# A change to a kernel

A Trainium2 kernel in raw Bass. Each change is traced through the code before it is run; then its result is given, and at the end why.

## The inputs

From the reference program:

~~~python
D_MODEL = 1024
BATCH = 1
SEQ = 512
DEPTH = 1
D_MIX = D_MODEL
D_S5 = D_MIX // 2
S5_GROUP = 16
N_S5_GROUPS = D_S5 // S5_GROUP
S5_STATE = 64
D_GDN = D_MIX - D_S5
GDN_HEAD_DIM = 128
N_GDN_HEADS = D_GDN // GDN_HEAD_DIM
CONV_WIDTH = 4
CHUNK = 64
D_IN = D_S5 + 4 * D_GDN + 2 * N_GDN_HEADS
N_EXPERT_GROUPS = 4
EXPERTS_PER_GROUP = 8
N_EXPERTS = N_EXPERT_GROUPS * EXPERTS_PER_GROUP
TOP_K_IN_GROUP = 2
D_EXPERT = D_MODEL // 4
N_MOD = 6
EPS = 1e-6
POOL_WIDTH = D_MODEL // 2
POOL_GROUPS = 4
POOL_GROUP_DIM = POOL_WIDTH // POOL_GROUPS
POOL_WINDOWS = (2, 4, 8, 16)
LRU_WIDTH = D_MODEL
LRU_HEADS = 16
LRU_HEAD_DIM = LRU_WIDTH // LRU_HEADS
RG_C = 8.0
IN_COLS = POOL_WIDTH + 2 * LRU_WIDTH + 2 * D_MODEL
N_GROUPS = 4
EXP_PER_GROUP = 4
N_EXP = N_GROUPS * EXP_PER_GROUP
TOP_K = 2
D_EXPERT_2 = D_MODEL // 2
_drawn_inputs = setup_inputs
def setup_inputs(seed=0):
    out = dict(first_inputs(seed))
    for name, value in second_inputs(seed + 1).items():
        if name != "x":
            out[name + "_2"] = value
    return out
def setup_inputs(seed=0):
    import zlib
    import numpy as np
    out = dict(_drawn_inputs(seed))
    spreads = {}
    factors = {'norm1_g': 4.548,
     'norm2_g': 3.514,
     'lam_re': 200.0,
     'lam_im': 3.611,
     'log_step': 3.437,
     's5_b_re': 6.56,
     's5_b_im': 21.31,
     's5_c_re': 4.607,
     's5_c_im': 21.588,
     'w_glu': 4.769,
     'b_glu': 55.818,
     'gdn_norm_g': 5.109,
     'norm1_g_2': 3.65,
     'pool_scale_2': 4.949,
     'conv_b_2': 2.999,
     'rg_b_r_2': 32.185,
     'rg_b_i_2': 8.0,
     'norm2_g_2': 2.743,
     'router_group_b_2': 5.149,
     'router_expert_b_2': 24.968,
     'norm_f_g_2': 22.9}
    for name, (base, spread) in spreads.items():
        noise = np.random.default_rng([zlib.crc32(name.encode()), seed]).standard_normal(out[name].shape)
        drawn = base * np.exp(spread * noise) if base else spread * noise
        out[name] = jnp.asarray(drawn.astype(out[name].dtype))
    for name, factor in factors.items():
        out[name] = (out[name] * factor).astype(out[name].dtype)
    return out
~~~

## The kernel

This version passes the check below. Parts that the changes do not touch are left out, as marked.

~~~python
from contextlib import ExitStack
import concourse.bass as bass
from concourse import mybir
F32 = mybir.dt.float32
I32 = mybir.dt.int32
U32 = mybir.dt.uint32
ALU = mybir.AluOpType
ACT = mybir.ActivationFunctionType
AX = mybir.AxisListType
P = 128
T = 512
NT = T // P
D = 1024
KD = D // P
HALF = 512
# ... lines 16 to 18 left out
CH = 64
# ... lines 20 to 25 left out
COLS = [("c", 8), ("s5_d", 4), ("b_glu", 4), ("conv_w", 48), ("gdn_g", 1), ("lam_re", 16), ("lam_im", 16),
# ... lines 27 to 32 left out
ADA0, NADA = 0, 4
IN0, NIN = 4, 5
# ... lines 35 to 43 left out
RING = 4
SLOT = 4096
UNIT = 6144
NU = 6
# ... lines 48 to 51 left out
class Experts:
    def __init__(self, tag, NE, NG, EG, HV, F, runs, slots, early, later, router, bias, gu, dn, gate, x_rows, y_rows,
# ... lines 54 to 62 left out
        self.base = [P // 4 * tiles.index(x) for x in range(NE)]
# ... lines 64 to 67 left out
        rows = [tiles[4 * i:4 * i + 4] for i in range(self.NP)]
        self.units = [(x, v) for row in rows for x in dict.fromkeys(row) if x < F for v in range(HV)][0:NU]
        self.steps, self.last, self.ups, self.downs = [], [], [], []
# ... lines 71 to 75 left out
        self.last = [0] * len(self.units)
        for row in rows:
            width = width_of(row)
            for v in range(HV):
                pieces = []
                for x in dict.fromkeys(row):
                    n = self.units.index((x, v))
                    self.last[n] = len(self.steps)
                    first = 32 * row.index(x)
# ... lines 85 to 121 left out
        self.eng, self.sem, self.n = eng, sem, 0
# ... lines 123 to 126 left out
    def link(self, ins):
        self.eng.wait_ge(self.sem, self.mark(ins))
# ... lines 129 to 146 left out
def over(ap, k):
    return ap.unsqueeze(2).to_broadcast([ap.shape[0], ap.shape[1], k])
def rows_of(ap, k):
    return ap.unsqueeze(1).to_broadcast([ap.shape[0], k, ap.shape[1]])
class Stream:
    def __init__(self, m, src):
        self.m, self.src, self.stop = m, src, len(src)
    def load(self, sp, lo, hi):
        for n in range(lo, min(hi, self.stop)):
            s, dst = n % RING, self.m.ring[:, n % RING, :]
            if self.src[n] is None:
                continue
            if n >= RING:
                sp.wait_ge(self.m.w_free[s], self.frees(n - RING))
            src = self.src[n]
            if n in LATE:
# ... lines 163 to 168 stand in the diff
        return self.loads(n) // 16
    def wait(self, pe, n):
        pe.wait_ge(self.m.w_ready[n % RING], self.loads(n))
    def free(self, ins, n):
        ins.then_inc(self.m.w_free[n % RING], 1)
    def wait_used(self, eng, n):
        eng.wait_ge(self.m.w_free[n % RING], self.frees(n))
# ... lines 176 to 182 left out
def token_mixer(nc, m, d, s5, g):
    with ExitStack() as ctx:
        sem = lambda name: ctx.enter_context(nc.semaphore(f"s5_{name}"))
        buf = m.spare.rearrange("p (n t) -> p n t", n=4)
        by_time = lambda ap: ap.rearrange("p (j n) -> p n j", j=4)
        ps = m.mix_ps
# ... lines 189 to 191 left out
        to_rows, rows, bu, rotated, x_out, y_mm, gel, to_ch, ch = \
            (sem(n) for n in ("torows", "rows", "bu", "rot", "x", "ymm", "gel", "toch", "ch"))
# ... lines 194 to 204 left out
        sq, length = cos_at.rearrange("p (b n) -> p b n", b=4), cos_at[:, 0:HALF]
# ... lines 206 to 222 left out
        half = [slice(0, CH), slice(CH, P)]
# ... lines 224 to 228 left out
        sqd, ssum, rec, root, lens, normed = (sem(n) for n in ("sqd", "ssum", "rec", "root", "lens", "normed"))
        grows, scores, diff, dec, egr, qd, x1, xi_ps, xi_ev = \
            (sem(n) for n in ("grows", "scores", "diff", "dec", "egr", "qd", "x1", "xips", "xiev"))
        cmr, cx, w_ev, upd, done, zs = (sem(n) for n in ("cmr", "cx", "wev", "upd", "done", "zs"))
# ... lines 233 to 235 left out
        b_rows, g_cols = m.big[0:NADA, 0:HALF], m.big[0:KD, 1536:1664]
        part = m.big[:, 2560:3584].rearrange("p (r n) -> p r n", r=2)
        fold = m.big[:, 3840:3968]
        bin_t = m.big[:, 3968:6016].rearrange("p (i r c) -> p i r c", i=NS5, r=2)
        eye2, by_row = m.big[:, 6016:6080], m.big[:, 6080:6096].rearrange("p (q r) -> p q r", r=4)
        shift, scale = m.big[:, 6096:6104], m.big[:, 6104:6112]
# ... lines 242 to 248 left out
        c_bc = m.mods[:, 3584:3840].rearrange("p (k n) -> p k n", k=KD)
# ... lines 250 to 253 left out
        (STEP, XR, RHO1, TH, K, R, HS, SN, BRE, BIM, DEN, CR, CI, RHO, TURN, T3, T0, T1, T2, T4) = \
            (sc[:, n, :] for n in range(20))
        x_ps, tp = ps[:, 4:6, :], ps[:, 6:8, :]
# ... lines 257 to 264 stand in the diff
        mod_ev, scale2_r, rows_st, shift_in, gate_in = (sem(n) for n in ("modev", "scale2", "rowsst", "shin", "gatein"))
        of_pair = lambda ap: ap.rearrange("p (n h) -> p n h", h=G16)
        by_lag = lambda ap, lags: ap.rearrange("p i (k h) -> p i k h", k=lags)
        def product_of(eng, n):
            if n % 4 == 3:
                m.stream.wait_used(eng, IN0 + n // 4)
# ... lines 271 to 274 left out
        first_slot, second_slot = (m.ring[:, (IN0 + n) % RING, :] for n in (1, 2))
# ... lines 276 to 282 left out
        def block_of(q, a, b):
            w = m.ring[:, (IN0 + q) % RING, :].rearrange("p (k n) -> p k n", k=KD)
            return w[:, 4 * b:4 * b + 4, 2 * a * P:2 * (a + 1) * P]
        def multiplied(eng, q, what):
            if what == "p4":
                m.stream.wait_used(eng, IN0 + q)
# ... lines 289 to 292 left out
        def moved_out(eng, q, what):
            eng.wait_ge(rows, 4 + ((3, "p1"), (4, "p1"), (4, "p5")).index((q, what)) + 1)
        def summed(eng, q, what):
            names = [(3, n) for n in ("t1", "s1", "t2", "s2", "s4", "t4", "s3", "t3")] + [(4, n) for n in ("s1", "s2", "s4", "s3")]
            eng.wait_ge(perm_own, 16 + names.index((q, what)) + 1)
        with nc.Block() as block:
            @block.sync
            def _(sp):
# ... lines 301 to 307 stand in the diff
                m.stream.load(sp, IN0 + RING, LATE[0])
                m.stream.load(sp, LATE[2], LATE[2] + 1)
                multiplied(sp, 4, "p3")
                sp.wait_ge(conv, 12)
                m.stream.load(sp, LATE[1], LATE[1] + 1)
                m.stream.wait_used(sp, IN0 + 4)
                sp.wait_ge(done, 10)
                m.stream.load(sp, LATE[0], LATE[0] + 1)
                m.stream.load(sp, LATE[3], LATE[7])
                m.stream.load(sp, OUT0, OUT0 + 2)
                m.stream.load(sp, LATE[7], LATE[7] + 1)
# ... lines 319 to 329 left out
            def _(pool):
# ... lines 331 to 337 left out
                st.link(pool.memset(fold, 0.0))
                for g in range(4):
                    pool.memset(fold[32 * g:32 * g + 1, :], 1.0).then_inc(fold_ready, 1)
# ... lines 341 to 346 stand in the diff
                st.link(pool.memset(m.upto[:], 1.0))
                st.link(pool.affine_select(out=m.upto[:], in_=m.upto[:], compare_op=ALU.is_ge, fill=0.0, base=0,
# ... lines 349 to 353 left out
                for n in range(6):
# ... lines 355 to 357 left out
                    st.link(pool.memset(mk, 1.0))
                    st.link(pool.affine_select(out=v, in_=v, compare_op=ALU.is_ge, fill=0.0, base=0,
# ... lines 360 to 374 stand in the diff
                    c = (8 - 4 * h + n % 4) * HALF
                    pool.dma_start(late_rows[h][g:g + 32, :], d["b_ada"][0, c:c + HALF].partition_broadcast(32)).then_inc(bias_in, 16)
# ... lines 377 to 384 left out
                m.stream.wait_used(pool, IN0 + 1)
                m.stream.wait(pool, IN0 + 3)
                pool.tensor_tensor(t1, b_of[0, 1], b_of[0, 0], ALU.subtract).then_inc(perm_own, 1)
                pool.tensor_tensor(*v_sums["s1"]).then_inc(perm_own, 1)
                summed(pool, 3, "t1")
                pool.tensor_tensor(t2, b_of[1, 1], t1, ALU.subtract).then_inc(perm_own, 1)
                m.stream.wait_used(pool, IN0 + 2)
                summed(pool, 3, "s1")
                pool.tensor_tensor(*v_sums["s2"]).then_inc(perm_own, 1)
                summed(pool, 3, "s2")
                pool.tensor_tensor(*v_sums["s4"]).then_inc(perm_own, 1)
                summed(pool, 3, "t2")
                pool.tensor_tensor(t4, b_of[1, 0], t2, ALU.subtract).then_inc(perm_own, 1)
                pool.tensor_tensor(*v_sums["s3"]).then_inc(perm_own, 1)
                pool.tensor_tensor(t3, b_of[1, 1], b_of[0, 1], ALU.subtract).then_inc(perm_own, 1)
                m.stream.wait(pool, IN0 + 4)
                multiplied(pool, 3, "p5")
                pool.tensor_tensor(*z_sums["s1"]).then_inc(perm_own, 1)
                multiplied(pool, 3, "p6")
                summed(pool, 4, "s1")
                pool.tensor_tensor(*z_sums["s2"]).then_inc(perm_own, 1)
                multiplied(pool, 3, "p3")
                summed(pool, 4, "s2")
                pool.tensor_tensor(*z_sums["s4"]).then_inc(perm_own, 1)
                pool.tensor_tensor(*z_sums["s3"]).then_inc(perm_own, 1)
# ... lines 410 to 422 left out
            def _(dve):
# ... lines 424 to 465 left out
                for k in range(KD):
                    dve.tensor_scalar(c_bc[:, k, :], m.ones[:, 0:32], c_act[:, k:k + 1], None, ALU.mult).then_inc(cb_done, 1)
# ... lines 468 to 508 left out
                dve.wait_ge(squared, NT)
                st.link(ts(ms[:], m.ss[:], 1.0 / D, EPS, ALU.mult, ALU.add))
                dve.reciprocal(ms[:], ms[:]).then_inc(inverse, 1)
# ... lines 512 to 530 left out
                def times_power(to, re, im, k, minus):
                    st.link(tt(to(0), re, over(pr(k), G16), ALU.mult))
                    st.link(tt(tb, im, over(pi(k), G16), ALU.mult))
                    st.link(tt(to(0), to(0), tb, ALU.subtract))
                    st.link(tt(to(1), re, over(pi(k), G16), ALU.mult))
                    st.link(tt(tb, im, over(pr(k), G16), ALU.mult))
                    if minus:
                        return stt(to(1), to(1), -1.0, tb, ALU.mult, ALU.subtract)
                    return tt(to(1), to(1), tb, ALU.add)
# ... lines 540 to 543 left out
                end.then_inc(bin_in, 1)
                dve.wait_ge(bin_in, 1)
                dve.wait_ge(skip_ps, 1)
# ... lines 547 to 556 stand in the diff
                    dve.tensor_scalar(m.a_t[:, k, :], m.a_t[:, k, :], scale[:, k:k + 1], shift[:, k:k + 1], ALU.mult, ALU.add)\
                       .then_inc(a_done, 1)
                st.link(dve.tensor_reduce(s5.fold8[:], m.ident[:].rearrange("p (a e) -> p e a", a=4)[:, 0:8, :], AX.X, ALU.add))
# ... lines 560 to 570 left out
                tt(v3(AD), gates[:, :, 0:4], rows_of(row_at(m.rows, "dt_bias"), NT), ALU.add).then_inc(gv, 1)
# ... lines 572 to 595 left out
                end.then_inc(taps_r, 1)
                dve.wait_ge(gc, 1)
                st.link(dve.tensor_copy(GC, ps[:, 5, 64:80]))
# ... lines 599 to 604 stand in the diff
                tt(eye_c, m.ident[:, 0:CH], m.ident[:, CH:P], ALU.add).then_inc(lvc, 1)
                for r in range(2):
                    st.link(dve.memset(pairs(s5.x[:, r, :])[:, :, 0], 0.0))
                def c11(q):
                    (to, moved), _ = ([r[:, :, h] for h in half_t] for r in rows_at[q])
                    moved_out(dve, q, "p1")
                    multiplied(dve, q, "p2")
                    tt(to, moved, both_p(1), ALU.add).then_inc(x_out, 1)
                def u2(q):
                    (_, moved), (to, _) = ([r[:, :, h] for h in half_t] for r in rows_at[q])
                    multiplied(dve, q, "p6")
                    tt(to, moved, both_p(3), ALU.add).then_inc(x_out, 1)
                def u4(q):
                    (_, to), (sums, p5) = ([r[:, :, h] for h in half_t] for r in rows_at[q])
# ... lines 619 to 624 left out
                    tt(to, sums, p5, ALU.add).then_inc(x_out, 1)
                def c12(q):
                    (_, to), _ = ([r[:, :, h] for h in half_t] for r in rows_at[q])
                    multiplied(dve, q, "p3")
                    added_up(dve, q, "u4")
                    tt(to, to, both_p(0), ALU.add).then_inc(x_out, 1)
                def u3(q):
                    _, (to, _) = ([r[:, :, h] for h in half_t] for r in rows_at[q])
                    multiplied(dve, q, "p7")
                    tt(to, to, both_p(1), ALU.add).then_inc(x_out, 1)
                def c22(q):
                    _, (sums, to) = ([r[:, :, h] for h in half_t] for r in rows_at[q])
                    added_up(dve, q, "u3")
                    tt(to, sums, both_p(2) if q == 3 else to, ALU.add).then_inc(x_out, 1)
                def c21(q):
# ... lines 640 to 642 left out
                    tt(to, to, both_p(3 if q == 3 else 0), ALU.add).then_inc(x_out, 1)
# ... lines 644 to 651 left out
                def bounded(t):
                    rows = h4(ps[:, 4 + 3 * (t % 2), :])
# ... lines 654 to 677 left out
                def update(i):
# ... lines 679 to 681 left out
                    if lv < 5:
                        both = xx[:, t].rearrange("p x h n -> p (x h n)")
                        tt(both, both, b, ALU.subtract).then_inc(done, 1)
# ... lines 685 to 825 left out
            def _(act):
# ... lines 827 to 843 left out
                def silu(n):
                    act.wait_ge(conv, n + 1)
                    to, o = (channels(n), channels(n, tap_sum(n))) if n < 8 else (tap_sum(n), tap_sum(n))
                    act.activation(to, o, ACT.Silu).then_inc(sil, 1)
# ... lines 848 to 853 left out
                def length_of(n):
                    if n >= 4:
                        act.wait_ge(ssum, n - 3)
                    act.activation(channels(n, sq[:, n % 4, :]), channels(n), ACT.Square).then_inc(sqd, 1)
                def block_out(q, what):
                    bank, home, h = (0, 0, 1) if what == "p1" else (2, 1, 1)
                    multiplied(act, q, what)
                    act.activation(rows_at[q][home][:, :, half_t[h]], both_p(bank), ACT.Copy).then_inc(rows, 1)
# ... lines 862 to 867 left out
                def tokens_out(t):
# ... lines 869 to 871 left out
                    for h in range(NH):
                        n, c = slice(h * P, (h + 1) * P), 4 * t + h
                        act.activation(k_tail[:, t, n], ps[:, 7, n], ACT.Copy, scale=EKT[:, c:c + 1]).then_inc(vk_ev, 1)
# ... lines 875 to 881 left out
                act.dma_start(b_rows, d["b_ada"].rearrange("o (n c) -> (o n) c", c=HALF)[0:NADA]).then_inc(rows_ready, 16)
                act.dma_start(m.rows[:], d["rows"].partition_broadcast(P)).then_inc(rows_ready, 16)
                act.dma_start(g_cols, d["norm1_g"].rearrange("(k n) -> k n", n=P)).then_inc(rows_ready, 16)
# ... lines 885 to 892 left out
                own.link(act.activation(s5.half_pi[:], m.ones[:, 0:1], ACT.Copy, scale=TWO_PI / 4))
# ... lines 894 to 897 left out
                def scaled_in(t):
                    if t >= 2:
                        act.wait_ge(turned, 2 * t - 2)
                    act.activation(x_n[:, t % 2, :], m.x[:, t, :], ACT.Copy, scale=rstd[:, t:t + 1]).then_inc(scaled, 1)
                def turned_out(t):
                    for h in range(2):
                        act.wait_ge(turned, 2 * t + h + 1)
                        act.activation(m.a_t[:, 4 * h:4 * h + 4, t * P:(t + 1) * P],
                                       x_ps[:, h, :].rearrange("p (k n) -> p k n", k=4), ACT.Copy).then_inc(a_out, 1)
                def part_out(n):
                    m.stream.wait_used(act, ADA0 + n)
                    if n >= 2:
                        act.wait_ge(folded, n - 1)
                    act.activation(part[:, n % 2, :], ps[:, n % 2, :], ACT.Copy).then_inc(ev, 1)
                act.wait_ge(m.x_in, 16)
                for t in range(NT):
                    if t:
                        act.wait_ge(squared, t)
                    act.activation(squares_of_x, m.x[:, t, :], ACT.Square, accum_out=m.ss[:, t:t + 1]).then_inc(squared, 1)
                act.wait_ge(inverse, 1)
                act.activation(rstd[:], ms[:], ACT.Sqrt).then_inc(rooted, 1)
                part_out(0)
                act.wait_ge(rooted, 1)
                scaled_in(0)
                scaled_in(1)
                turned_out(0)
                scaled_in(2)
# ... lines 925 to 932 stand in the diff
                act.wait_ge(gm, 1)
                act.activation(partial, ps[:, 3, :], ACT.Copy).then_inc(gp, 1)
# ... lines 935 to 942 left out
                own.link(act.activation(NAB, NAB, ACT.Exp, scale=-1.0))
                own.link(act.activation(SP, NAB, ACT.Ln, bias=1.0))
                act.activation(EA[:, 0:NH], row_at(m.rows, "a_log"), ACT.Exp).then_inc(ga, 1)
                channels_out(1)
                act.wait_ge(angle, 1)
                own.link(act.activation(s5.sin, s5.cos, ACT.Sin, scale=TWO_PI))
                own.link(act.activation(s5.cos, s5.cos, ACT.Abs))
                act.activation(s5.cos, s5.cos, ACT.Sin, scale=-TWO_PI, bias=s5.half_pi[:]).then_inc(waves, 1)
# ... lines 951 to 992 left out
                act.activation(length, length, ACT.Sqrt).then_inc(root, 1)
# ... lines 994 to 1038 left out
                for c in range(8):
                    t, s = c // 2, half[1 - c % 2]
# ... lines 1041 to 1058 left out
            def _(pe):
                def bank_free(n):
                    if n >= 4:
                        pe.wait_ge(conv, n - 3)
                    else:
                        pe.wait_ge(copied, n + 1)
# ... lines 1065 to 1077 stand in the diff
                        m.stream.free(last, c)
                    else:
                        last.then_inc(mm, 1)
# ... lines 1081 to 1086 left out
                def p1(q):
                    m.stream.wait(pe, IN0 + q)
# ... lines 1089 to 1137 left out
                def inputs(q):
                    pe.wait_ge(rows, 4)
# ... lines 1140 to 1163 left out
                def turn_back(q):
# ... lines 1165 to 1167 left out
                    for j in range(4):
                        for i in range(4):
                            last = pe.matmul(back[32 * i:32 * i + 32, j * P:(j + 1) * P], s5.of_time[:, j, :], m.u_t[:, q, i * P:(i + 1) * P],
# ... lines 1171 to 1176 stand in the diff
                    for a in range(2):
                        last = pe.matmul(ps[:, 5, 96 + 16 * a:112 + 16 * a], m.same[:, CH * a:CH * a + 1].to_broadcast([P, P]), G,
                                         start=True, stop=True)
                    last.then_inc(gc, 1)
                def add_squares(n):
# ... lines 1182 to 1185 left out
                    pe.matmul(ps[o, 4, :], m.strip[:, 31 - n // 4:63 - n // 4], sq[:, n % 4, :], start=(n < 4), stop=(n >= 4))\
                      .then_inc(ssum, 1)
                def spread(n):
                    o, c = slice(32 * (n % 4), 32 * (n % 4) + 32), 32 * (n % 4) + n // 4
                    pe.wait_ge(root, 1)
                    if n >= 4:
                        pe.wait_ge(normed, 4)
                    pe.matmul(ps[:, 4 + n % 4, :], m.ident[o, c:c + 1].to_broadcast([32, P]), length[o, :], start=True, stop=True)\
                      .then_inc(lens, 1)
                def score(t):
# ... lines 1196 to 1203 left out
                    for h in range(NH):
                        n, c = slice(h * P, (h + 1) * P), 4 * t + h
                        last = pe.matmul(ps[:, ba, n], G[:, c:c + 1].to_broadcast([P, P]), m.upto[:], start=True, stop=True)
# ... lines 1207 to 1226 left out
                def first(i):
# ... lines 1228 to 1234 left out
                    if lv > 1:
                        pe.wait_ge(done, i - 3)
# ... lines 1237 to 1241 left out
                def second(i):
                    lv, t = steps[i]
                    pe.wait_ge(w_ev, i + 1)
                    if i >= 3:
                        pe.wait_ge(done, i - 2)
# ... lines 1247 to 1265 left out
                def values(t):
# ... lines 1267 to 1270 left out
                    elif t == 1:
                        pe.wait_ge(done, 20)
# ... lines 1273 to 1284 left out
                def glu(lo, hi):
                    w = m.ring[:, GLU0 % RING, 0:2048].rearrange("p (k n) -> p k n", k=4)
                    for n in range(lo, hi):
                        q, k = n // 4, n % 4
                        if n == 0:
                            m.stream.wait(pe, GLU0)
# ... lines 1291 to 1315 left out
                def attend(c):
                    t, s, o = c // 2, half[c % 2], half[1 - c % 2]
# ... lines 1318 to 1335 left out
                def mixed(q, lo, hi):
                    if lo == 4:
                        m.stream.wait(pe, OUT0 + q)
                        pe.wait_ge(o_q, 6 + q)
                        pe.wait_ge(fin, 2)
                    w = m.ring[:, (OUT0 + q) % RING, :].rearrange("p (k n) -> p k n", k=KD)
                    for k in range(lo, hi):
                        if k < 4:
                            pe.wait_ge(yout, k + 1)
                        pe.matmul(ps[:, 2 + q, :], m.y_t[:, k, 0:P], w[:, k, :], start=(k == 4), stop=(k == 3))
# ... lines 1346 to 1356 stand in the diff
                    for j in range(4):
                        last = pe.matmul(tp[:, 0, 0:NS5], s5.perm[:, j, :], m.big[:, 6080:6096], start=(j == 0), stop=(j == 3))
                    last.then_inc(skip_ps, 1)
                def turn_bin(b):
                    pe.wait_ge(bin_in, 1)
                    pe.wait_ge(skip_out, 1)
                    if b >= 2:
                        pe.wait_ge(bin_out, b - 1)
                    for i in range(4 * b, 4 * b + 4):
                        for r in range(2):
                            for g in range(2):
                                s, o = slice(CH * g, CH * g + CH), CH * (2 * (i % 4) + r)
                                last = pe.matmul(tp[s, b % 2, o:o + CH], bin_t[s, i, r, :], m.ident[s, s], start=True, stop=True)
                    last.then_inc(bin_turned, 1)
# ... lines 1371 to 1379 left out
                def turn(t):
                    pe.wait_ge(scaled, t + 1)
                    for h in range(2):
                        if t:
                            pe.wait_ge(a_out, 2 * t - 1 + h)
                        for k in range(4):
                            c = 4 * h + k
# ... lines 1387 to 1403 stand in the diff
                    m.stream.wait(pe, LATE[i])
                    if i == 0:
# ... lines 1406 to 1408 left out
                    w = m.ring[:, LATE[i] % RING, :].rearrange("p (c k n) -> p c k n", c=4, k=2)
                    for k in range(2):
                        for c in range(4):
                            o = slice(32 * c, 32 * c + 32)
                            last = pe.matmul(late_bank[h][o, :], c_bc[:, 2 * j + k, :], w[:, c, k, :],
                                             start=(j == 0 and k == 0), stop=(j == 3 and k == 1))
                    m.stream.free(last, LATE[i])
                def warm_up(n):
                    pe.wait_ge(const, 2)
                    pe.wait_ge(par, 16)
                    for _ in range(n):
                        pe.matmul(ps[:, 2, :], m.ident[:], m.par[:, KD:KD + HALF], start=True, stop=True)
                def unread(*widths):
                    for n in widths:
                        pe.matmul(ps[:, 2, 0:n], m.ident[:], m.x[:, 0, 0:n], start=True, stop=True)
# ... lines 1424 to 1433 left out
                    last.then_inc(gf, 1)
                warm_up(7)
# ... lines 1436 to 1460 stand in the diff
                product(1)
                taps_of(0)
# ... lines 1463 to 1563 left out
def load_up(sp, m, c, n, job):
# ... lines 1565 to 1567 left out
    src = c.gu[job] if isinstance(job, int) else c.gu[bass.ds(job, 1)].rearrange("o p n -> (o p) n")
# ... lines 1569 to 1572 left out
def load_down(sp, m, c, n, job):
# ... lines 1574 to 1576 left out
    src = c.dn[job] if isinstance(job, int) else c.dn[bass.ds(job, 1)].rearrange("o p n -> (o p) n")
# ... lines 1578 to 1582 left out
    for n, part in parts:
# ... lines 1584 to 1588 left out
def mix_and_route(nc, m, c, chunk0, gate, scale, shift, g_src, mixer, ctx, x):
    NE, NG, EG, F, NR, NP = c.NE, c.NG, c.EG, c.F, c.NR, c.NP
    NL, NS = NG + NE, NP + EXTRA
    sem = lambda name: ctx.enter_context(nc.semaphore(f"{c.tag}r_{name}"))
    sb = lambda name, shape, dt=F32: ctx.enter_context(nc.sbuf_tensor(f"{c.tag}r_{name}", shape, dt))
    ps = x.ps
    mm, sc, ev, kept, sq, inv, root = (sem(n) for n in ("mm", "sc", "ev", "kept", "sq", "inv", "root"))
    a_ready, tr, ev_a, ev_v, flat_lg, lg_out, logit, g_in = \
        (sem(n) for n in ("a", "tr", "eva", "evv", "lt", "lo", "lg", "gin"))
# ... lines 1598 to 1600 left out
        (sem(n) for n in ("ready", "both", "cnt", "small", "spread", "rank", "hot", "tab", "own", "ex", "wide", "ord"))
    first_hot, half = sem("fhot"), sem("half")
    x.kept = kept
    a_done, chosen, own_t = x.exps, x.chosen, sem("ownt")
# ... lines 1605 to 1608 left out
    if g_src is not None:
        scale = m.mods[:, 4 * D:5 * D]
# ... lines 1611 to 1618 left out
    fold = slots[:].rearrange("p t e -> p (t e)")[:, 0:NL]
    gpen = sb("gpen", [P, NT, NG])
    w_lg = at(m.par, c.router).rearrange("p (k n) -> p k n", k=KD)
    cols = m.route_cols
# ... lines 1623 to 1626 left out
    (GMAX, GI, PSUM_, V1, I1, V2, I2, E2, R, DV) = (one[:, n, :] for n in range(10))
# ... lines 1628 to 1632 left out
    first = list(dict.fromkeys(who for who, _ in c.units[0:NU] if c.base[who] < P))
# ... lines 1634 to 1675 left out
        for ap, pat, base, chan in ((iot[:], [[1, 32]], 0, 0), (iot_m[:], [[1, 32]], -64, 0),
                                    (row_of[:].rearrange("p (q a b) -> p q a b", q=4, a=8), [[32, 4], [1, 8], [8, 4]], 0, 0),
                                    (ids[:], [[P, NT], [T, 2]], -8192, 1), (e_col[:], [[0, 1]], 0, 1),
                                    (steps4[:], [[P, 4]], 0, 0)):
# ... lines 1680 to 1842 left out
    def vector(dve):
        st = Steps(dve, own)
        tt, ts, stt, red = dve.tensor_tensor, dve.tensor_scalar, dve.scalar_tensor_tensor, dve.tensor_reduce
# ... lines 1846 to 1872 left out
        def turned(t):
# ... lines 1874 to 1998 left out
        st = Steps(dve, own_t)
        ts, stt = dve.tensor_scalar, dve.scalar_tensor_tensor
# ... lines 2001 to 2010 left out
def gather(pool, m, c, i):
    to = m.y_t[:].rearrange("p k n -> p (k n)").rearrange("p (b n) -> p b n", b=4)[:, i % 2, :]
    pool.indirect_dma_start(to, None, c.x_rows, bass.IndirectOffsetOnAxis(c.token[:, i:i + 1], 0), bounds_check=T - 1,
                            oob_is_err=False).then_inc(c.got[i % 2], 16)
def experts(nc, m, c, tail_of, ctx, x):
    HV, NP, NJ = c.HV, c.NP, len(c.steps)
    sem = lambda name: ctx.enter_context(nc.semaphore(f"{c.tag}x_{name}"))
    sb = lambda name, shape, dt=F32: ctx.enter_context(nc.sbuf_tensor(f"{c.tag}x_{name}", shape, dt))
# ... lines 2019 to 2022 left out
    hs, h, ht, ps, tr, xa, xd = x.hs, x.h, x.ht, x.ps, x.tr, x.xa, x.xd
    ovf, in_x = sb("ovf", [1, 1 + EXTRA]), sb("in_x", [1, 2, c.NE])
    sl, hr, htr, hte, ya, yd, own, listed, complete = \
        (sem(n) for n in ("sl", "hr", "htr", "hte", "ya", "yd", "own", "lst", "complete"))
# ... lines 2027 to 2089 left out
    def tensor(pe):
        def turn(i):
            pe.wait_ge(c.got[i % 2], 16 * ((i + 1) // 2))
            pe.wait_ge(xa, i)
            pe.wait_ge(xd, i)
            for k in range(KD):
                last = pe.transpose(ps[:, k // 4, (k % 4) * P:(k % 4 + 1) * P], xg[:, i % 2, k * P:(k + 1) * P], m.ident[:])
            last.then_inc(tr, 1)
# ... lines 2098 to 2195 left out
    def vector(dve):
        st = Steps(dve, own)
        tt, ts, stt, red = dve.tensor_tensor, dve.tensor_scalar, dve.scalar_tensor_tensor, dve.tensor_reduce
        (PSUM_, E2, R) = (c.one[:, n, :] for n in (2, 7, 8))
# ... lines 2200 to 2216 left out
        def picks(l):
            slot, first = x.weight[:, 2], float((NP - L) * P)
# ... lines 2219 to 2267 left out
def overflow(nc, m, c, x, ctx):
    sem = lambda name: ctx.enter_context(nc.semaphore(f"{c.tag}o_{name}"))
    sb = lambda name, shape, dt=F32: ctx.enter_context(nc.sbuf_tensor(f"{c.tag}o_{name}", shape, dt))
    HV, NP, NJ = c.HV, c.NP, len(c.steps)
    wg = m.units[:, 3, 0:SLOT].rearrange("p (k n) -> p k n", k=KD)
    wd = m.units[:, 3, SLOT:UNIT].rearrange("p (k n) -> p k n", k=2)
    xg, ysb, xt, hs, h, ht, ps = m.units[:, 2, 0:D], m.units[:, 2, D:2 * D], x.xt, x.hs, x.h, x.ht, x.ps
    idx, to, dest = sb("idx", [P, 1], U32), sb("to", [P, 1], U32), sb("dest", [P, 2], U32)
    got = c.got_over
    stored = c.stored_over
    clean, wr, wr2, idx_r, tr, xe, up, sl, hr, htr, hte, down, ye = \
        (sem(n) for n in ("clean", "wr", "wr2", "idx", "tr", "xe", "up", "sl", "hr", "htr", "hte", "dn", "ye"))
# ... lines 2280 to 2282 left out
    def tiles(eng, body, before, behind=None):
# ... lines 2284 to 2291 left out
    def sync(sp):
# ... lines 2293 to 2308 left out
        def behind():
            rows = c.y_rows.rearrange("(k t p) n -> t p k n", k=2, t=NT)
# ... lines 2311 to 2393 left out
    def vector(dve):
# ... lines 2395 to 2397 left out
        def body(i):
# ... lines 2399 to 2401 left out
            if c.gate is not None:
                dve.wait_ge(down, i * HV + HV)
                for q in range(2):
                    cols = slice(q * HALF, (q + 1) * HALF)
# ... lines 2406 to 2419 left out
def load_rows(sp, c, y):
    rows = c.y_rows.rearrange("(k t p) n -> t p k n", k=2, t=NT)
# ... lines 2422 to 2429 left out
def last_rows(pe, c, x, sem):
    first = c.NP - c.KEPT
    def add(t, q, l):
        half = slice(q * HALF, (q + 1) * HALF)
# ... lines 2434 to 2458 left out
def combine_and_store(nc, m, c, x, ctx, d):
    sem = lambda name: ctx.enter_context(nc.semaphore(f"{c.tag}c_{name}"))
# ... lines 2461 to 2465 left out
    g_in, done, own, sq, inv, root, scaled, fin_a, fin_v, stored, most, last = \
        (sem(n) for n in ("g", "done", "own", "sq", "inv", "root", "z", "fina", "finv", "stored", "most", "last"))
# ... lines 2468 to 2502 left out
    def vector(dve):
        st = chain
        stt, ts, tt = dve.scalar_tensor_tensor, dve.tensor_scalar, dve.tensor_tensor
        def scale(t, q):
# ... lines 2507 to 2533 left out
def second_mixer(m, d):
# ... lines 2535 to 2544 left out
    cols = lambda ap, k: {(a, b): ap[:, a * k:(a + 1) * k, 1 - b, :] for a in range(2) for b in range(2)}
    first = offset_of("b_re")
# ... lines 2547 to 2551 left out
def combine_and_project(nc, m, c, x, ctx, d, s):
    N = NIN2 * 4
    sem = lambda name: ctx.enter_context(nc.semaphore(f"p2_{name}"))
    sb = lambda name, shape: ctx.enter_context(nc.sbuf_tensor(f"p2_{name}", shape, F32))
    pz, ps = x.ps[:, 0:4, :], x.ps[:, 4:8, :]
# ... lines 2557 to 2564 left out
    g_in, added, scaled, sq_x, sq_z, inv, root, a_ready, tr, ev, fin = \
        (sem(n) for n in ("g", "add", "z", "sqx", "sqz", "inv", "root", "a", "tr", "ev", "fin"))
    part = lambda n: m.mods[:, n * T:(n + 1) * T]
# ... lines 2568 to 2571 left out
    own, pown, sums_r, conv, gmm, ra, aa, sq, mu_r, mu_q, pin, pmm, pev, ca, cv, cnt_r, xdone = \
        (sem(n) for n in ("own", "pown", "sums", "conv", "gmm", "ra", "aa", "sq", "mur", "muq", "pin", "pmm",
                          "pev", "ca", "cv", "cnt", "xd"))
# ... lines 2575 to 2648 left out
    def tensor(pe):
        def turn(t):
            pe.wait_ge(a_ready, t + 1)
            for k in range(KD):
                last = pe.transpose(x.ps[:, 2 * t + k // 4, (k % 4) * P:(k % 4 + 1) * P], y[t][:, 1, k * P:(k + 1) * P], m.ident[:])
            last.then_inc(tr, 1)
# ... lines 2655 to 2663 left out
        def gates_of(q):
# ... lines 2665 to 2667 left out
            for k in range(2):
                for h in range(2):
                    rows, to = head[h], head[h if k == 0 else 1 - h]
# ... lines 2671 to 2679 left out
        def part(bank, left, right):
# ... lines 2681 to 2753 left out
    def scalar(act):
        st = Steps(act, sq)
# ... lines 2756 to 2767 left out
        def turned(t):
# ... lines 2769 to 2852 left out
    def gpsimd(pool):
        st = Steps(pool, pown)
# ... lines 2855 to 2878 left out
        def average(g):
# ... lines 2880 to 2882 left out
            src, dst = w2, w3
            for k in range(g + 1):
# ... lines 2885 to 2887 left out
                src, dst = dst, src
# ... lines 2889 to 2918 left out
    def vector(dve):
        st = Steps(dve, own)
        tt, ts, stt = dve.tensor_tensor, dve.tensor_scalar, dve.scalar_tensor_tensor
        def scale(t):
# ... lines 2923 to 3040 left out
class Merge:
    def __init__(self, m, c, s, sem, ps, a0, a1):
        self.m, self.s, self.ps = m, s, ps
        self.mm, self.added, self.moved, self.weights, self.done, self.own = \
# ... lines 3045 to 3065 left out
    def block(self, w, u, a, b):
        ap = self.m.ring[:, self.chunk(w, u) % RING, :]
        n, k = (D, 2) if w == "a" else (HALF, 4)
        first = (HALF * u if w == "a" else 0) + 2 * P * a
# ... lines 3070 to 3085 left out
    def part(self, pe, w, u, bank, left, right):
# ... lines 3087 to 3118 left out
        last = self.part(pe, w, u, 3, self.block(w, u, 1, 1), t[4])
# ... lines 3120 to 3156 left out
    def vector(self, dve):
        st = Steps(dve, self.own)
# ... lines 3159 to 3168 left out
        def gated(w, u, r, n):
            rows = self.sums[w, u][r][:, :, n]
# ... lines 3171 to 3216 left out
        sem = lambda name: ctx.enter_context(nc.semaphore(f"{c.tag}_{name}"))
# ... lines 3218 to 3224 left out
        x.ps = m.mix_ps if gate is not None else ctx.enter_context(nc.psum_tensor(f"{c.tag}_ps", [P, 8, HALF], F32))
        x.tr, x.xa, x.xd, x.chosen, x.order_r, x.exps = (sem(n) for n in ("tr", "xa", "xd", "tok", "ord", "ad"))
# ... lines 3227 to 3252 left out
def program(nc, d):
    with ExitStack() as ctx:
        sb = lambda name, shape, dt=F32: ctx.enter_context(nc.sbuf_tensor(name, shape, dt))
        sem = lambda name: ctx.enter_context(nc.semaphore(name))
# ... lines 3257 to 3259 left out
        d["y_rows"] = nc.dram_tensor("y_rows", (2 * T, D), F32, kind="Internal").ap()
# ... lines 3261 to 3265 left out
        m.ring = m.store[:, 0:RING * SLOT].rearrange("p (s n) -> p s n", s=RING)
# ... lines 3267 to 3269 left out
        m.rows = sb("rows", [P, NROW])
        m.ident, m.ones, m.tri = sb("ident", [P, P]), sb("ones", [P, P]), sb("tri", [P, P])
        masks = sb("masks", [P, D])
# ... lines 3273 to 3277 left out
        m.w_ready = [sem(f"w_ready{n}") for n in range(RING)]
        m.w_free = [sem(f"w_free{n}") for n in range(RING)]
# ... lines 3280 to 3283 left out
        with nc.semaphore("first_of_phases") as first:
# ... lines 3285 to 3288 left out
        src = [d["w_ada"][n] for n in range(NADA)] + [d["w_in"][n] for n in range(NIN)] + late[0:4] + [d["w_glu"]] + late[4:8]
# ... lines 3290 to 3293 left out
        m.stream = Stream(m, src)
# ... lines 3295 to 3344 left out
def _layouts(i):
# ... lines 3346 to 3358 left out
    cols = dict(
# ... lines 3360 to 3369 left out
    half = lambda w: w.reshape(16, D, 2, 256).transpose(0, 2, 1, 3).reshape(32, D, 256)
    dn = lambda w: f(w.reshape(32, 2, P, D).transpose(0, 2, 1, 3).reshape(32, P, 2 * D))
    heads = lambda w: w.reshape(8, P, 64).transpose(1, 0, 2).reshape(P, -1)
    return dict(
        x=f(i["x"][0].reshape(NT, P, D).transpose(1, 0, 2)),
        cols=f(np.concatenate([cols[n].reshape(P, k) for n, k in COLS], 1)),
        rows=f(np.concatenate([i["a_log"][0], i["dt_bias"][0], i["router_group_b_2"][0], i["router_expert_b_2"][0]])),
# ... lines 3377 to 3397 left out
~~~

## The check

Each version is built for the chip and then run in the instruction-level simulator with its race detector on. The run must end, and the outputs must be finite and agree with the reference within bounds. A version can fail by a data race, a semaphore race, a deadlock, NaN or inf, wrong values, a read of memory that it has not written, or a refusal by the build. The simulator fills memory that was never written with NaN and refuses most reads of bytes that still belong to an earlier tile.

## Change 1, to the kernel above

~~~diff
--- before.py
+++ after.py
@@ -163,6 +163,12 @@
                 sp.dma_start(dst.rearrange("p (c n) -> p c n", c=4), src).then_inc(self.m.w_ready[s], 16)
             else:
                 sp.dma_start(dst[:, 0:src.shape[1]], src).then_inc(self.m.w_ready[s], 16)
+    def load_halves(self, sp, n, first):
+        s, half = n % RING, SLOT // 2
+        if n >= RING:
+            sp.wait_ge(self.m.w_free[s], self.frees(n - RING))
+        sp.dma_start(self.m.ring[:, s, 0:half], self.src[n][:, 0:half]).then_inc(first, 16)
+        sp.dma_start(self.m.ring[:, s, half:], self.src[n][:, half:]).then_inc(self.m.w_ready[s], 16)
     def loads(self, n):
         return 16 * sum(1 for k in range(n % RING, n + 1, RING) if self.src[k] is not None)
     def frees(self, n):
@@ -257,8 +263,9 @@
         par, const, c_done, cb_done, fold_ready = sem("par"), sem("const"), sem("cact"), sem("cbc"), sem("fold")
         ev, pool_own, rows_ready, c_in = sem("ev"), sem("pool"), sem("rowsin"), sem("cin")
         lam_a, lam_v = sem("lama"), sem("lamv")
-        folded, squared, inverse, rooted, scaled, columns, scale_in, turned, a_out, a_done = \
-            (sem(f"n1_{n}") for n in ("folded", "sq", "inv", "root", "scaled", "cols", "scale", "tr", "out", "done"))
+        folded, squared, inverse, rooted, scaled, scale_in, turned, a_out, a_done = \
+            (sem(f"n1_{n}") for n in ("folded", "sq", "inv", "root", "scaled", "scale", "tr", "out", "done"))
+        ada_half, in_half, masks_r = sem("ada_half"), sem("in_half"), sem("masks_r")
         skip_in, skip_ps, skip_out, bin_in, bin_turned, bin_out, taps_in, taps_ps, taps_r, perm_own, padded = \
             (sem(n) for n in ("skipin", "skip", "skipout", "bin", "bturn", "bout", "tin", "tps", "tapsr", "perm", "pad"))
         bias_in, g_in, mod_st, mods_in = m.late_sems
@@ -301,7 +308,10 @@
                 sp.dma_start(m.par[:, 0:KD], d["cols"][:, 0:KD]).then_inc(c_in, 16)
                 sp.dma_start(m.par[:, KD:], d["cols"][:, KD:]).then_inc(par, 16)
                 sp.dma_start(m.x[:], d["x"]).then_inc(m.x_in, 16)
-                m.stream.load(sp, ADA0, IN0 + RING)
+                m.stream.load(sp, ADA0, ADA0 + 3)
+                m.stream.load_halves(sp, ADA0 + 3, ada_half)
+                m.stream.load_halves(sp, IN0, in_half)
+                m.stream.load(sp, IN0 + 1, IN0 + RING)
                 sp.wait_ge(m.x_in, 16)
                 for k in range(2):
                     sp.dma_start(d["y_rows"][k * T:(k + 1) * T].rearrange("(t p) n -> p t n", p=P), m.x[:]).then_inc(finite, 16)
@@ -341,6 +351,14 @@
                     pool.wait_ge(fold_ready, g + 1)
                 pool.iota(m.t_row[:], [[1, T]], base=0, channel_multiplier=0,
                           allow_small_or_imprecise_dtypes=True).then_inc(const, 1)
+                st.link(pool.memset(s5.perm, 0.0))
+                for r in range(4):
+                    rows = slice(32 * r, 32 * r + 32)
+                    for j in range(4):
+                        to = s5.perm[rows, j, :].rearrange("p (g j h) -> p g j h", g=2, j=4)[:, :, j, :]
+                        pool.tensor_copy(to, m.ident[rows, 32 * r:32 * r + 32].rearrange("p (g h) -> p g h", g=2))\
+                            .then_inc(perm_own, 1)
+                pool.wait_ge(perm_own, 16)
                 st.link(pool.memset(m.tri[:], 1.0))
                 st.link(pool.affine_select(out=m.tri[:], in_=m.tri[:], compare_op=ALU.is_gt, fill=0.0, base=0,
                                            pattern=[[1, P]], channel_multiplier=-1))
@@ -360,15 +378,9 @@
                                                pattern=[[-2 * b, P // (2 * b)], [0, 2 * b]], channel_multiplier=1))
                     st.link(pool.affine_select(out=v, in_=v, compare_op=ALU.is_gt, fill=0.0, base=b,
                                                pattern=[[2 * b, P // (2 * b)], [0, 2 * b]], channel_multiplier=-1))
-                    st.link(pool.memset(v[:, :, 0:b], 0.0))
-                st.link(pool.memset(s5.perm, 0.0))
-                for r in range(4):
-                    rows = slice(32 * r, 32 * r + 32)
-                    for j in range(4):
-                        to = s5.perm[rows, j, :].rearrange("p (g j h) -> p g j h", g=2, j=4)[:, :, j, :]
-                        pool.tensor_copy(to, m.ident[rows, 32 * r:32 * r + 32].rearrange("p (g h) -> p g h", g=2))\
-                            .then_inc(perm_own, 1)
-                pool.wait_ge(perm_own, 16)
+                    if n < 5:
+                        st.link(pool.memset(v[:, :, 0:b], 0.0))
+                pool.memset(v[:, :, 0:b], 0.0).then_inc(masks_r, 1)
                 pool.wait_ge(gm, 1)
                 for n in range(8):
                     h, g = n // 4, 32 * (n % 4)
@@ -547,10 +559,11 @@
                 dve.tensor_copy(skip[:], tp[:, 0, 0:NS5]).then_inc(skip_out, 1)
                 for r in range(2):
                     st.link(dve.tensor_copy(by_lag(b_rep[:, :, r, :], 4), bb[r].unsqueeze(2).to_broadcast([P, NS5, 4, G16])))
-                dve.wait_ge(columns, 1)
-                st.link(dve.tensor_copy(shift, ps[:, 3, 0:8]))
-                st.link(dve.tensor_copy(scale, ps[:, 3, 16:24]))
-                stt(scale, ps[:, 3, 8:16], 1.0, scale, ALU.add, ALU.mult).then_inc(scale_in, 1)
+                dve.wait_ge(folded, 2)
+                st.link(dve.tensor_copy(shift, ps[:, 2, 0:8]))
+                st.link(dve.tensor_copy(scale, ps[:, 2, 8:16]))
+                dve.wait_ge(folded, 4)
+                stt(scale, ps[:, 3, 0:8], 1.0, scale, ALU.add, ALU.mult).then_inc(scale_in, 1)
                 dve.wait_ge(a_out, 2 * NT)
                 dve.wait_ge(scale_in, 1)
                 for k in range(KD):
@@ -599,6 +612,7 @@
                 tt(DT, ps[:, 5, 80:96], GC, ALU.subtract).then_inc(gcd, 1)
                 st.link(dve.tensor_copy(s5.of_time.rearrange("p j (g h) -> p j g h", g=2),
                                         m.ident[:].rearrange("p (g j h) -> p j g h", g=2, j=4)))
+                dve.wait_ge(masks_r, 1)
                 tt(m.level[:, :, 0:CH], m.level[:, :, 0:CH], m.level[:, :, CH:P], ALU.add).then_inc(lvc, 1)
                 dve.wait_ge(lvc, 1)
                 tt(upto_c, m.upto[:, 0:CH], m.upto[:, CH:P], ALU.add).then_inc(lvc, 1)
@@ -925,8 +939,8 @@
                 part_out(1)
                 turned_out(1)
                 scaled_in(3)
+                turned_out(2)
                 part_out(2)
-                turned_out(2)
                 turned_out(3)
                 part_out(3)
                 bin_copy(0)
@@ -1065,13 +1079,17 @@
                 def product(n):
                     c, j = IN0 + n // 4, n % 4
                     w = m.ring[:, c % RING, :].rearrange("p (k n) -> p k n", k=KD)
-                    if j == 0:
+                    if n == 0:
+                        pe.wait_ge(in_half, 16)
+                    elif j == 0:
                         m.stream.wait(pe, c)
                     if n >= 4:
                         bank_free(n - 4)
                     for k in range(KD):
                         if n == 0:
                             pe.wait_ge(a_done, k + 1)
+                            if k == 4:
+                                m.stream.wait(pe, c)
                         last = pe.matmul(ps[:, n % 4, :], w[:, k, j * P:(j + 1) * P], m.a_t[:, k, :],
                                          start=(k == 0), stop=(k == KD - 1))
                     if j == 3:
@@ -1171,6 +1189,7 @@
                                              start=True, stop=True)
                     last.then_inc(to_ch, 1)
                 def chunk_ends():
+                    pe.wait_ge(masks_r, 1)
                     pe.wait_ge(gv, 2)
                     pe.matmul(ps[:, 5, 64:80], m.upto[:], G, start=True, stop=True)
                     pe.matmul(ps[:, 5, 80:96], m.same[:], G, start=True, stop=True)
@@ -1346,11 +1365,11 @@
                 def columns_of(n):
                     pe.wait_ge(ev, n + 1)
                     for j in range(4):
-                        last = pe.matmul(ps[:, 3, 4 * n + j:4 * n + j + 1], part[:, n % 2, j * P:(j + 1) * P], fold[:, 0:1],
+                        last = pe.matmul(ps[:, 2 + n // 2, 4 * (n % 2) + j:4 * (n % 2) + j + 1], part[:, n % 2, j * P:(j + 1) * P], fold[:, 0:1],
                                          start=True, stop=True)
                     last.then_inc(folded, 1)
-                    if n == 3:
-                        pe.matmul(ps[:, 3, 16:24], g_cols, m.ident[0:KD, 0:KD], start=True, stop=True).then_inc(columns, 1)
+                def gain_columns():
+                    pe.matmul(ps[:, 2, 8:16], g_cols, m.ident[0:KD, 0:KD], start=True, stop=True)
                 def skip_rows():
                     pe.wait_ge(perm_own, 16)
                     pe.wait_ge(skip_in, 1)
@@ -1387,17 +1406,25 @@
                             last = pe.transpose(x_ps[:, h, k * P:(k + 1) * P], x_n[:, t % 2, c * P:(c + 1) * P], m.ident[:])
                         last.then_inc(turned, 1)
                 def modulation(n):
-                    m.stream.wait(pe, ADA0 + n)
+                    if n < 3:
+                        m.stream.wait(pe, ADA0 + n)
+                    else:
+                        pe.wait_ge(ada_half, 16)
                     if n >= 2:
                         pe.wait_ge(ev, n - 1)
                     w = m.ring[:, n % RING, :].rearrange("p (k n) -> p k n", k=KD)
-                    for k in range(KD):
-                        g = slice(32 * (k % 4), 32 * (k % 4) + 32)
-                        last = pe.matmul(ps[g, n % 2, :], c_bc[:, k, :], w[:, k, :], start=(k < 4), stop=False)
+                    for k in range(4):
+                        g = slice(32 * k, 32 * k + 32)
+                        pe.matmul(ps[g, n % 2, :], c_bc[:, k, :], w[:, k, :], start=True, stop=False)
                     for a4 in range(4):
                         g, cols = slice(32 * a4, 32 * a4 + 32), slice(a4 * P, (a4 + 1) * P)
-                        last = pe.matmul(ps[g, n % 2, cols], m.ident[0:NADA, n:n + 1].to_broadcast([NADA, 32]), b_rows[:, cols],
-                                         start=False, stop=True)
+                        pe.matmul(ps[g, n % 2, cols], m.ident[0:NADA, n:n + 1].to_broadcast([NADA, 32]), b_rows[:, cols],
+                                  start=False, stop=False)
+                    if n == 3:
+                        m.stream.wait(pe, ADA0 + 3)
+                    for k in range(4, KD):
+                        g = slice(32 * (k - 4), 32 * (k - 4) + 32)
+                        last = pe.matmul(ps[g, n % 2, :], c_bc[:, k, :], w[:, k, :], start=False, stop=True)
                     m.stream.free(last, ADA0 + n)
                 def late_part(i):
                     h, j = i // 4, i % 4
@@ -1436,25 +1463,25 @@
                 pe.wait_ge(cb_done, KD)
                 pe.wait_ge(rows_ready, 48)
                 pe.wait_ge(fold_ready, 4)
+                skip_rows()
                 modulation(0)
-                skip_rows()
+                warm_up(1)
+                gain_columns()
                 columns_of(0)
                 turn(0)
                 modulation(1)
                 turn(1)
                 columns_of(1)
+                turn(2)
                 modulation(2)
-                turn(2)
+                turn(3)
                 columns_of(2)
-                turn(3)
                 modulation(3)
-                unread(3 * P)
+                turn_bin(0)
                 columns_of(3)
-                unread(2 * P)
-                turn_bin(0)
+                turn_bin(1)
                 product(0)
                 gate_sums()
-                turn_bin(1)
                 turn_bin(2)
                 gate_columns()
                 turn_bin(3)
~~~

### Trace

1. Hunks in order.
 - `load_halves`: two DMAs into one ring slot, columns 0:2048 on `first`, 2048:4096 on `w_ready[s]`.
 - Semaphores: `columns` goes; `ada_half`, `in_half`, `masks_r` come.
 - SP: chunks 3 (slot 3) and 4 (slot 0) load in halves.
 - Pool: `s5.perm` is built before `m.tri`; the last memset of the n=5 mask increments `masks_r`.
 - DVE: shift and gain come from bank 2, scale from bank 3, under `folded` 2 and 4; `masks_r` is awaited before `m.level` is folded.
 - ACT: `part_out(2)` moves behind `turned_out(2)`.
 - PE `product`: n=0 waits `in_half`, then `w_ready` at k=4.
 - PE `chunk_ends` waits `masks_r`.
 - PE `columns_of`: banks 2 and 3; `gain_columns` writes bank 2, 8:16.
 - PE `modulation`: k 0..3, bias, k 4..7, split wait for n=3.
 - PE order: `skip_rows` first, `unread` removed, one `warm_up(1)`, `turn_bin(0)` and `turn_bin(1)` earlier.

2. Halves. `w` has k=8 blocks of 4096/8 = 512 columns, so k 0..3 are columns 0:2048, exactly the first DMA. Chunk 3 has n < RING and needs no free. Chunk 4 waits `w_free[0]` at `frees(0)`, incremented by the last matmul of `modulation(0)`. `w_ready[3]` still gains 16 for chunk 3, and `w_ready[0]` reaches 32 with chunk 4, so `loads` stays right. SP covers 0..2, 3, 4, 5..7, the same eight chunks.

3. Can a half be read before it lands? `modulation(3)` waits `ada_half` 16 before k=0 and `m.stream.wait(pe, ADA0 + 3)` before k=4. `product(0)` waits `in_half` 16, then at k==4 `m.stream.wait(pe, c)`. Each half semaphore has one DMA and the full 16 is awaited, as the Trainium skill requires. `product(1..3)` follow on PE. Slot reuse by chunks 7 and 8 waits for PE's free, which lies behind both waits. Closed.

4. Accumulation. For k 0..3 each quadrant gets one `start=True` over all 512 columns, which sets every bit there. Bias then adds in 128 columns per quadrant, and k 4..7 add to all four quadrants with `start=False`. No second start hits that bank until `modulation(n+2)`, held by `ev >= n+1`. The sum has the same terms as before. The column fold over 128 partitions sees the same total.

5. Column placement. n=0,1 write bank 2 at 0:4 and 4:8; n=2,3 write bank 3 at 0:4 and 4:8. DVE reads `ps[:, 2, 0:8]` as shift, `ps[:, 2, 8:16]` as gain, `ps[:, 3, 0:8]` as scale. Starts by later column matmuls clear bits, not data, so the gain survives `columns_of(0)`. `warm_up(1)` writes all of bank 2, but precedes `gain_columns`. The gain's operand `g_cols` is covered by `rows_ready` 48, awaited above, and `m.ident` by `const` 2, awaited in `warm_up`.

6. Is the gain complete when DVE reads it, with no increment of its own? `folded >= 2` comes from `columns_of(1)`, later on PE, and the skill states that matmuls complete in program order. Closed.

7. Bank conflicts while DVE reads bank 2. After `columns_of(1)` PE touches: `turn(2)` banks 4,5; `modulation(2)` bank 0; `turn(3)` 4,5; `columns_of(2)` bank 3; `modulation(3)` bank 1; `turn_bin(0)` bank 6; `columns_of(3)` bank 3; `turn_bin(1)` bank 7; `product(0)` bank 0. The `unread` calls, which wrote bank 2, are gone from this stretch. `product(2)` writes bank 2 only after `product(0)` saw `a_done`, and DVE issues that behind `scale_in`, hence behind both bank reads. DVE reads bank 3 after `folded` 4; the next bank 3 writer printed or implied by `partial` is behind `product(0)`. Closed. `product(0)` and `product(1)` reuse banks 0 and 1 after `columns_of(2)` and `columns_of(3)` saw `ev` 3 and 4.

8. Progress of PE against ACT.
 - `columns_of(0)` needs ev 1: `part_out(0)` follows `modulation(0)`.
 - `turn(0)` gives turned 2, so `turned_out(0)` and `scaled_in(2)` run.
 - `modulation(1)` lets `part_out(1)` run. `turn(1)` needs a_out 1,2, given. `columns_of(1)` needs ev 2, given.
 - `turned_out(1)`, `scaled_in(3)` need turned 4, given. `turn(2)` needs scaled 3 and a_out 3,4, given.
 - `turned_out(2)` needs turned 6, given, with no part required first. `modulation(2)` needs ev 1.
 - `turn(3)` needs scaled 4 and a_out 5,6: given before `part_out(2)`.
 - `columns_of(2)` needs ev 3: `part_out(2)` needs chunk 2 freed and folded 1, given.
 - `modulation(3)` needs ev 2. `columns_of(3)` needs ev 4: `part_out(3)` needs turned 8, chunk 3 freed and folded 2, given.
 The new ACT order matches the new PE order.

9. Can `turn_bin(0)` block `columns_of(3)`? It needs `bin_in` and `skip_out`, both from DVE ahead of `wait_ge(folded, 2)`. `skip_out` needs `skip_ps`, now the first PE product of this stretch. `turn_bin(1)` has b < 2, so no `bin_out` wait. `turn_bin(2)` needs `bin_copy(0)`, which ACT reaches after `part_out(3)`. Bank 6 was read by the skip copy before `skip_out`. Closed.

10. Can `skip_rows` at the front block? It waits `perm_own` 16, reached by Pool before any wait on PE's later work, and `skip_in` 1, whose producer is left out. The visible ACT run from `part_out(0)` to `bin_copy(0)` holds no such increment, and the printed DVE waits before `skip_ps` include `squared`, which needs no modulation. Nothing printed makes `skip_in` depend on `modulation(0)`.

11. Pool order and `perm`. The copies read `m.ident`; its build is in left-out lines, before `fold` and the iota. The memset of `perm` is linked and all 16 increments are awaited, so `summed` at 16 + index still counts from 16. The storage of `s5.perm` is left out.

12. Masks. Formerly `perm_own` 16 also meant finished masks; now it does not. Who reads them? `chunk_ends` reads `m.upto` and `m.same` and waits `masks_r`. DVE's `m.level` and `upto_c` wait it too. `score` reads `m.upto` with `G`, the gate product that `chunk_ends` sums; their PE call order is left out. `m.tri` has no printed use in this block. All mask steps are linked except the last, which carries `masks_r` itself; v and b keep the n=5 values after the loop, and n<5 memsets stay linked. Pool reaches `masks_r` before waiting `gm`, so no cycle. A reader in left-out lines, `m.strip` included if it is built with the masks, would be the only exposure.

13. Legality. New operands are the same kinds: SBUF matmul inputs, PSUM outputs of under one bank, one PSUM input per DVE instruction (`stt` takes `ps` and SBUF `scale`). No printed use of `columns` remains. Net two more semaphores; the total cannot be formed.

14. Weighing. No printed access lacks an ordering. The riskiest is moving the masks behind `perm_own`, closed for printed readers by `pe.wait_ge(masks_r, 1)` and `dve.wait_ge(masks_r, 1)`; next is bank 2 under DVE's read, closed by `pe.wait_ge(a_done, k + 1)`. The forecast is a pass, with leftover risk in unseen mask readers.

Verdict before the run: it passes the check (chance of passing: 82 in 100).

### Result

The version passed the check. It also gave the right result on a Trainium2 chip.

## Why change 1 passed

A near version failed with a data race:

~~~text
RaceCondition: Single-core race (core 0)
READ(masks) without proper synchronization with prior op WRITE(masks) which is Pool instruction #37, but this READ is only synchronized with Pool instructions through #33.
Prior Instruction I-160 :  PL TensorScalarAffineSelect wait:S[s5_pool]>=8 out=[dt.float32@masks_set:[[1024, 128], [1, 128]]] in=[R[Pool_zero], dt.float32@masks_set:[[1024, 128], [1, 128]]] base=0 pattern=[[1, 128]] channel_multiplier=-1 compare_op=AluOpType.is_ge fill_value=nan  update:S[s5_pool]++1
[cut]
~~~

From that version to this one:

~~~diff
--- before.py
+++ after.py
@@ -266,5 +266,5 @@
         folded, squared, inverse, rooted, scaled, scale_in, turned, a_out, a_done = \
             (sem(f"n1_{n}") for n in ("folded", "sq", "inv", "root", "scaled", "scale", "tr", "out", "done"))
-        ada_half, in_half = sem("ada_half"), sem("in_half")
+        ada_half, in_half, masks_r = sem("ada_half"), sem("in_half"), sem("masks_r")
         skip_in, skip_ps, skip_out, bin_in, bin_turned, bin_out, taps_in, taps_ps, taps_r, perm_own, padded = \
             (sem(n) for n in ("skipin", "skip", "skipout", "bin", "bturn", "bout", "tin", "tps", "tapsr", "perm", "pad"))
@@ -379,5 +379,7 @@
                     st.link(pool.affine_select(out=v, in_=v, compare_op=ALU.is_gt, fill=0.0, base=b,
                                                pattern=[[2 * b, P // (2 * b)], [0, 2 * b]], channel_multiplier=-1))
-                    st.link(pool.memset(v[:, :, 0:b], 0.0))
+                    if n < 5:
+                        st.link(pool.memset(v[:, :, 0:b], 0.0))
+                pool.memset(v[:, :, 0:b], 0.0).then_inc(masks_r, 1)
                 pool.wait_ge(gm, 1)
                 for n in range(8):
@@ -611,4 +613,5 @@
                 st.link(dve.tensor_copy(s5.of_time.rearrange("p j (g h) -> p j g h", g=2),
                                         m.ident[:].rearrange("p (g j h) -> p j g h", g=2, j=4)))
+                dve.wait_ge(masks_r, 1)
                 tt(m.level[:, :, 0:CH], m.level[:, :, 0:CH], m.level[:, :, CH:P], ALU.add).then_inc(lvc, 1)
                 dve.wait_ge(lvc, 1)
@@ -1187,4 +1190,5 @@
                     last.then_inc(to_ch, 1)
                 def chunk_ends():
+                    pe.wait_ge(masks_r, 1)
                     pe.wait_ge(gv, 2)
                     pe.matmul(ps[:, 5, 64:80], m.upto[:], G, start=True, stop=True)
@@ -1460,8 +1464,8 @@
                 pe.wait_ge(rows_ready, 48)
                 pe.wait_ge(fold_ready, 4)
-                gain_columns()
                 skip_rows()
                 modulation(0)
                 warm_up(1)
+                gain_columns()
                 columns_of(0)
                 turn(0)
~~~

Change 1 moves the `s5.perm` copies ahead of the masks. Before it, `perm_own` at 16 came after every linked mask step, so PE's wait in `skip_rows` also covered `m.upto`. Now 16 means only that `s5.perm` is built.

What keeps this right is `pool.memset(v[:, :, 0:b], 0.0).then_inc(masks_r, 1)`, issued after the linked mask steps. It is awaited by `pe.wait_ge(masks_r, 1)` in `chunk_ends` and by `dve.wait_ge(masks_r, 1)` before `m.level` is folded and `upto_c` is formed.

The near version has neither the increment nor the waits. It also calls `gain_columns()` before `warm_up(1)`, which writes all of bank 2 and would overwrite the gain; that second difference touches no mask and is not the race reported. Its message names an unsynchronised read of `masks` against Pool instruction #37, an `is_ge` `affine_select` over 128 columns; in the code that is the build of `m.upto`. The reader is ordered only through #33. Four instructions follow the last copy up to it: memset and select for `m.tri`, then memset and select for `m.upto`. So #33 fits the last `s5.perm` copy.

The message does not name the reader. It is likely the `m.upto` matmul in `chunk_ends`, since DVE reaches `upto_c` only after `dve.wait_ge(gc, 1)`.

The deciding rule comes from the code and the message: a semaphore wait covers only writes ordered before the increments it counts.

The trace in hindsight. The forecast was right. Step 12 decided it: it saw that `perm_own` 16 had lost its meaning of finished masks and found `masks_r` before the reads in `chunk_ends` and on DVE. Step 9 rests on the left-out body of `bin_copy`, step 10 on the left-out producer of `skip_in`, step 11 on the left-out build of `m.ident` and storage of `s5.perm`, and step 12 on the unprinted order of `score` and readers of `m.strip`. The clean run settles, for the simulator, that none of these hangs or races. The right result on the chip agrees for that run.

To carry over. When a block that ends in a counted wait is moved ahead of other writes on its engine, list every reader that relied on that count for those writes, and check that each now waits on an increment placed after them.
